# A change to a kernel

A Trainium2 kernel in raw Bass. Each change is traced through the code before it is run; then its result is given, and at the end why.

## The inputs

From the reference program:

~~~python
D_MODEL = 1024
BATCH = 1
SEQ = 256
DEPTH = 1
DEC_BATCH = 8
DEC_SEQ = 1
PAST_LEN = 2048
PAGE_SIZE = 128
D_MIX = D_MODEL
CONV_CH = D_MIX // 2
CONV_WIDTH = 31
GDN_HEADS = 4
GDN_DK = 128
GDN_DV = 128
GDN_QK = GDN_HEADS * GDN_DK
GDN_V = GDN_HEADS * GDN_DV
QKV_CH = 2 * GDN_QK + GDN_V
SHORT_CONV = 4
GDN_CHUNK = 64
N_MEM = 256
X_HEADS = 4
X_HEAD_DIM = D_MODEL // X_HEADS
N_EXPERTS = 32
TOP_K = 4
D_EXPERT = D_MODEL
SWIGLU_LIMIT = 7.0
SWIGLU_ALPHA = 1.702
NORM_EPS = 1e-6
OFF_QKV = 2 * CONV_CH
OFF_Z = OFF_QKV + QKV_CH
OFF_A = OFF_Z + GDN_V
OFF_B = OFF_A + GDN_HEADS
P_IN = OFF_B + GDN_HEADS
kernel_name = 'hymba_conformer_gdn_moe_step'
~~~

The reference program's inputs, by name, type and shape:

~~~text
x_prompt: float32 [1, 256, 1024]
mem_prompt: float32 [1, 256, 1024]
x_sample: float32 [8, 1, 1024]
state_conformer_conv: float32 [1, 8, 30, 512]
state_gdn_conv: float32 [1, 8, 3, 1536]
state_gdn: float32 [1, 8, 4, 128, 128]
cache_mem_k: float32 [1, 8, 256, 4, 256]
cache_mem_v: float32 [1, 8, 256, 4, 256]
w_in: float32 [1, 1024, 3080]
b_glu: float32 [1, 1024]
w_dw: float32 [1, 31, 512]
b_dw: float32 [1, 512]
ln_g: float32 [1, 512]
ln_b: float32 [1, 512]
w_sc: float32 [1, 4, 1536]
a_log: float32 [1, 4]
dt_bias: float32 [1, 4]
g_onorm: float32 [1, 128]
w_out: float32 [1, 1024, 1024]
g_mix: float32 [1, 1024]
g_xattn: float32 [1, 1024]
g_mem: float32 [1, 1024]
w_xq: float32 [1, 1024, 1024]
w_mk: float32 [1, 1024, 1024]
w_mv: float32 [1, 1024, 1024]
w_xo: float32 [1, 1024, 1024]
g_moe: float32 [1, 1024]
w_router: float32 [1, 1024, 32]
b_router: float32 [1, 32]
w_gu: float32 [1, 32, 1024, 2048]
b_gu: float32 [1, 32, 2048]
w_dn: float32 [1, 32, 1024, 1024]
b_dn: float32 [1, 32, 1024]
g_final: float32 [1024]
~~~

## The kernel

This version passes the check below. Parts that the changes do not touch are left out, as marked.

~~~python
import math
from contextlib import ExitStack
import concourse.bass as bass
from concourse import mybir
ALU = mybir.AluOpType
ACT = mybir.ActivationFunctionType
AX = mybir.AxisListType
F32 = mybir.dt.float32
I32 = mybir.dt.int32
U32 = mybir.dt.uint32
P = 128
def pre_moe_jobs(levels, sample_groups):
    jobs = [("x_t", c) for c in range(8)]
    jobs += [("param", 0), ("param", 1), ("mix_norm",), ("short_hist",), ("ab",), ("qkv", 0), ("ab_t",)]
    jobs += [("qkv", f) for f in range(1, 4)] + [("conv_hist", j) for j in range(2)]
    jobs += [("qkv", f) for f in range(4, 12)]
    jobs += [("z", 0), ("decay_small",)]
    jobs += [("decay_row", 0), ("decay_row", 1), ("beta_row", 0), ("beta_row", 1)]
    jobs += [("l2", f) for f in (4, 5, 6, 7, 0, 1, 2, 3)] + [("z", 1), ("kk", 0), ("kk", 1)]
    jobs += [("inv_t", 0, 0), ("inv_t", 0, 1)]
    fill = [[("z", 2)], [("v_tok", 0), ("v_tok", 1)], [("z", 3)], [("k_tok", 0), ("k_tok", 1), ("qk", 0), ("qk", 1)]]
    fill += [[(n, i)] for i in range(4) for n in ("glu_b", "glu_a")]
    for lv in range(1, levels):
        jobs += [("inv_x", lv, 0), ("inv_x", lv, 1)]
        jobs += fill.pop(0)
        jobs += [("inv_d", lv, 0), ("inv_d", lv, 1)]
        if lv < levels - 1:
            jobs += fill.pop(0)
            jobs += [("inv_t", lv, 0), ("inv_t", lv, 1)]
    for f in fill:
        jobs += f
    jobs += [("w_neg",), ("v_new", 0), ("state", 0), ("v_new", 1), ("o_t", 0), ("o_t", 1), ("state", 1)]
    jobs += [("tail_g", j) for j in range(3)] + [("tail_c",)]
    jobs += [("s_decay",), ("s_kq",), ("s_read",)] + [("mem_t", c) for c in range(8)]
    jobs += [("s_outer", g) for g in range(sample_groups)] + [("mem_norm",)]
    jobs += [("mk", t) for t in range(4)]
    jobs += [("o_norm", h) for h in range(4)]
    jobs += [("mv", 0), ("mv", 1)] + [("mk_t", j) for j in range(4)]
    jobs += [("ln_mean",), ("mv", 2), ("ln_var",), ("mv", 3)]
    jobs += [("w_out", d) for d in range(8)] + [("x_norm",)]
    jobs += [("q_s",)] + [("xq", d) for d in range(8)] + [("s_score_t",)]
    for t in range(2):
        jobs += [("score", t, 0), ("score", t, 1)]
    for t in range(2):
        jobs += [("prob_t", t, 0), ("prob_t", t, 1)]
        jobs += [("s_prob_t",)] if t == 0 else [("s_attn", 0)]
    jobs += [("attn", d) for d in range(8)] + [("s_attn", 1), ("s_attn_t",)]
    jobs += [("xo", d) for d in range(8)] + [("moe_norm",)]
    jobs += [("logits",), ("h_tok", 0), ("h_tok", 1), ("logits_t",)] + [("h_tok", i) for i in range(2, 6)]
    jobs += [("position",), ("gate_t",)]
    jobs += [("b_dn", d) for d in range(8)]
    return jobs
def bass_hymba_step(nc, a, outs):
    (x_prompt, mem_prompt, x_sample, st_conf, st_short, st_gdn, cache_k, cache_v, w_in, b_glu, w_dw, b_dw,
     ln_g, ln_b, w_sc, a_log, dt_bias, g_onorm, w_out, g_mix, g_xattn, g_mem, w_xq, w_mk, w_mv, w_xo, g_moe,
     w_router, b_router, w_gu, b_gu, w_dn, b_dn, g_final) = a
    (y_prompt, y_sample, o_conf_p, o_short_p, o_gdn_p, o_mem_k, o_mem_v, o_conf_s, o_short_s, o_gdn_s) = outs
    TP = x_prompt.shape[1]
    TS = x_sample.shape[0]
    T = TP + TS
    D = x_prompt.shape[2]
    KT = D // P
    NT = TP // P
    H = st_gdn.shape[2]
    BH = TS * H
    E = w_gu.shape[1]
    TAPS = w_dw.shape[1]
    HC = TAPS - 1
    SC = w_sc.shape[1]
    HS = SC - 1
    QF = w_sc.shape[2] // P
    CF = w_dw.shape[2] // P
    NMEM = mem_prompt.shape[1]
    XH = cache_k.shape[3]
    XD = cache_k.shape[4]
    LEVELS = 7
    SLOTS = 64
    EPS = 1e-6
    SCATTER_BANKS = (7, 6, 0, 1)
    GROUP = 4
    NG = BH // GROUP
    ROWS = [(0, 0, P), (1, P, P), (2, TP, TS)]
    with ExitStack() as ctx:
        def sb(name, shape, dt=F32):
            t = ctx.enter_context(nc.sbuf_tensor(name, shape, dt))
            return t[tuple(slice(None) for _ in shape)]
        sems = {}
        def sem(name):
            if name not in sems:
                sems[name] = ctx.enter_context(nc.semaphore(name))
            return sems[name]
        bank = [ctx.enter_context(nc.psum_tensor(f"bank{i}", [P, 512], F32)) for i in range(8)]
        JOB = {key: n for n, key in enumerate(pre_moe_jobs(LEVELS, NG))}
        N_PRE = len(JOB)
        TAIL = {key: n for n, key in enumerate([("fin_norm",)] + [("y_t", i) for i in range(6)])}
        def job(key):
            return (N_PRE + (-N_PRE) % 8 + TAIL[key]) if key in TAIL else JOB[key]
        def ps(key):
            return bank[job(key) % 8]
        def open_bank(pe, key):
            n = job(key)
            if key in TAIL:
                if TAIL[key] >= 8:
                    pe.wait_ge(sem(f"drained{n % 8}"), n // 8)
                return
            if n >= 8:
                pe.wait_ge(sem(f"drained{n % 8}"), n // 8)
        def uses(key):
            n = job(key)
            if key in TAIL:
                return sum(1 for m in range(N_PRE) if m % 8 == n % 8) + 1 + TAIL[key] // 8
            return n // 8 + 1
        def filled(ins, key):
            ins.then_inc(sem(f"filled{job(key) % 8}"), 1)
        def drained(ins, key):
            ins.then_inc(sem(f"drained{job(key) % 8}"), 1)
        def wait_filled(eng, *key):
            eng.wait_ge(sem(f"filled{job(key) % 8}"), uses(key))
        def wait_drained(eng, *key):
            eng.wait_ge(sem(f"drained{job(key) % 8}"), uses(key))
        ring = sb("ring", [P, 12, 2048])
        region_m = sb("region_m", [P, 8192])
        region_p = sb("region_p", [P, 10560])
        scratch = ring[:, 8:12, :].rearrange("p s n -> p (s n)")
        def carve(base, at, n, dims=None, **sizes):
            v = base[:, at:at + n]
            return v.rearrange(dims, **sizes) if dims else v
        ident = sb("ident", [P, P])
        tri = sb("tri", [P, P])
        tri_strict = sb("tri_strict", [P, P])
        ones = sb("ones", [P, P])
        iota = sb("iota", [P, 2 * SLOTS])
        par = sb("par", [P, 2, P])
        xT = sb("xT", [P, KT, T])
# ... lines 135 to 157 left out
        def tiles(base, at):
            return [carve(base, at + c * 512, 512, "p (h n) -> p h n", h=H) for c in range(NT)]
# ... lines 160 to 173 left out
        mk_tok = mem_tok
        mv_tok = carve(region_m, 6144, 2 * D, "p (t d) -> p t d", t=2)
        qT = carve(region_p, 0, KT * T, "p (c t) -> p c t", c=KT)
        oT = carve(region_p, 2112, KT * T, "p (c t) -> p c t", c=KT)
        probs = carve(region_p, 4224, 2048, "p (t h m) -> p t h m", t=NT, h=XH)
        pT = carve(region_p, 6272, 2048, "p (h u t) -> p h u t", h=XH, u=2)
        q_bc = carve(region_p, 8320, 2048, "p (s n) -> p s n", s=2)
        kv = [v.rearrange("p (t d) -> p t d", t=2)
              for v in [ring[:, 8 + i, :] for i in range(4)] + [region_m[:, 0:2048], region_m[:, 4096:6144]]]
        NKV = len(kv)
        s_sc = sb("s_sc", [P, 2, BH])
        s_pr = mix[0:BH, 0, 0:NMEM]
        q_s = mix[0:TS, 2:6, :].rearrange("p a b -> p (a b)")[:, 0:D]
        s_attn_rows = mix[:, 2:4, :].rearrange("p a b -> p (a b)")[:, 0:512]
        s_pT = mix[:, 6:8, :].rearrange("p a b -> p (a b)")[:, 0:2 * TS * BH].rearrange("p (m b c) -> p m b c", m=2, b=TS)
        x_sq = hT
# ... lines 190 to 195 left out
        mask = carve(region_p, 3392, 3 * E, "p (t e) -> p t e", t=3)
        gate = carve(region_p, 3488, 3 * E, "p (t e) -> p t e", t=3)
        posm = carve(region_p, 3584, 3 * E, "p (t e) -> p t e", t=3)
        neg_top = carve(region_p, 3680, 4)
        gsum = carve(region_p, 3688, 4)
        cmax = carve(region_p, 3696, 8)
        gateT = carve(region_p, 3712, T)
        sel = carve(region_p, 4000, 3 * SLOTS, "p (t s) -> p t s", t=3)
        gsel = carve(region_p, 4192, 3 * P, "p (t s) -> p t s", t=3)
        scat = carve(region_p, 4576, T)
        one_hot = carve(region_p, 4840, SLOTS)
        hg_rows = carve(region_p, 4904, 512)
        xg = carve(region_p, 5416, 512)
        xl = carve(region_p, 5928, 512)
        sg = carve(region_p, 6440, 512)
        act_rows = carve(region_p, 6952, 512)
        y_rows = carve(region_p, 7464, 512)
        hg = carve(region_p, 7976, 512, "p (c m) -> p c m", c=4)
        act_t = carve(region_p, 8488, 512, "p (c m) -> p c m", c=4)
        b_gu_sb = carve(region_m, 2048, 2 * D)
        b_dn_sb = carve(region_m, 1024, D)
        n_items_i = sb("n_items_i", [P, 1], I32)
        q_scratch = nc.dram_tensor("q_scratch", (TS, D), F32, kind="Internal").ap()
        PR = {}
# ... lines 220 to 224 left out
        PAR_ROWS = at
        DW_ROWS = TAPS * CF
        def pcol(name, i):
            return par[:, 0, PR[name] + i:PR[name] + i + 1]
        def dw(tap, f):
            return par[:, 1, tap * CF + f:tap * CF + f + 1]
# ... lines 231 to 253 left out
        def cols(w, c0):
            return w[0, :, c0:c0 + 512].rearrange("(k p) n -> p k n", p=P)
        GROUPS = [("qkv", w_in, 1024), ("qkv", w_in, 1536), ("qkv", w_in, 2048), ("z", w_in, 2560),
# ... lines 257 to 259 left out
        LAST = [("qkv", 3), ("qkv", 7), ("qkv", 11), ("z", 3), ("glu_b", 3), ("glu_a", 3), ("mk", 1), ("mk", 3),
                ("mv", 1), ("mv", 3), ("w_out", 3), ("w_out", 7), ("xq", 3), ("xq", 7), ("xo", 3), ("xo", 7)]
        def wslot(g):
            return ring[:, 2 * (g % 4):2 * (g % 4) + 2, :].rearrange("p s n -> p (s n)").rearrange(
                "p (k n) -> p k n", k=KT)
        block = ctx.enter_context(nc.Block())
        def gu_piece(e, k):
            return w_gu[0, e, k * P:(k + 1) * P, :]
        def dn_piece(e, j):
            return w_dn[0, e, 2 * j * P:2 * (j + 1) * P, :].rearrange("(t p) n -> p t n", p=P)
        @block.sync
        def _(sp):
            sp.dma_start(x_tok[:, 0:2, :], x_prompt[0].rearrange("(t p) d -> p t d", p=P)).then_inc(sem("x_in"), 16)
            sp.dma_start(x_tok[0:TS, 2, :], x_sample[:, 0, :]).then_inc(sem("x_in"), 16)
            def load_kv(i):
# ... lines 275 to 284 left out
                if i >= NKV:
                    j = i - NKV
                    if j < TS:
                        sp.wait_ge(sem("k_used"), j + 1)
                    else:
                        sp.wait_ge(sem("v_used"), j - TS + 1)
# ... lines 291 to 310 left out
            for s in (0, 1, 2, 3, 8, 9, 10, 11, 4, 5, 6, 7):
# ... lines 312 to 316 left out
                dst = ring[:, s, :] if s < 8 else ring[:, s, :].rearrange("p (t n) -> p t n", t=2)
                sp.dma_start(dst, src).then_inc(sem(f"piece{s}"), 16)
            sp.wait_ge(sem("routed"), 1)
            n = sp.value_load(n_items_i[0:1, 0:1], min_val=E, max_val=5 * E)
            with sp.Fori(1, n) as i:
                e = i % E
                for s in range(12):
                    sp.wait_ge(sem("piece_used"), 12 * i + (s - 11))
                    src = gu_piece(e, s) if s < 8 else dn_piece(e, s - 8)
                    dst = ring[:, s, :] if s < 8 else ring[:, s, :].rearrange("p (t n) -> p t n", t=2)
                    sp.dma_start(dst, src).then_inc(sem(f"piece{s}"), 16)
        @block.gpsimd
        def _(pool):
# ... lines 330 to 386 left out
                wait_drained(pool, "mv", t)
            pool.dma_start(o_mem_v[0, 0].rearrange("(t p) h d -> p t (h d)", p=P), mv_tok).then_inc(sem("mv_out"), 16)
            wait_drained(pool, "q_s")
            pool.dma_start(q_scratch, q_s).then_inc(sem("q_scratch"), 16)
            pool.wait_ge(sem("q_scratch"), 16)
            for b in range(TS):
                if b >= 2:
                    pool.wait_ge(sem("k_used"), b - 1)
                pool.dma_start(q_bc[:, b % 2, :], q_scratch[b:b + 1, :].to_broadcast([P, D])).then_inc(
                    sem(f"q_bc{b % 2}"), 16)
            for d in range(8):
                wait_drained(pool, "attn", d)
            wait_filled(pool, "s_attn", 1)
            pool.wait_ge(sem("mk_out"), 16)
            pool.wait_ge(sem("mv_out"), 16)
            pool.memset(b_gu_sb, 0.0).then_inc(sem("b_gu_zero"), 1)
            pool.wait_ge(sem("b_gu_zero"), 1)
            pool.dma_start(b_gu_sb[0:E, :], b_gu[0]).then_inc(sem("b_gu_in"), 16)
            pool.dma_start(b_dn_sb[0:E, :], b_dn[0]).then_inc(sem("b_dn_in"), 16)
            pool.wait_ge(sem("stores"), 32)
            for t, r0, m in ROWS:
                wait_drained(pool, "y_t", 2 * t)
                wait_drained(pool, "y_t", 2 * t + 1)
                dst = y_prompt[0, r0:r0 + P, :] if t < 2 else y_sample[:, 0, :]
                pool.dma_start(dst, y_out[0:m, t, :]).then_inc(sem("stores"), 16)
            pool.wait_ge(sem("stores"), 16 * 5)
        @block.tensor
        def _(pe):
            def project(key, g, f, src, width, ready=None):
                open_bank(pe, key)
                pe.wait_ge(sem(f"group{g % 4}"), 16 * (g // 4 + 1))
                w = wslot(g)
                for k in range(KT):
                    if ready is not None:
                        pe.wait_ge(sem(ready), k + 1)
                    m = pe.matmul(ps(key)[:, 0:width], w[:, k, f * P:(f + 1) * P], src[:, k, 0:width],
                                  start=(k == 0), stop=(k == KT - 1))
                filled(m, key)
            def column_sums(key, sq, n, width, ready=None):
                open_bank(pe, key)
                for k in range(n):
                    if ready is not None:
                        pe.wait_ge(sem(ready), k + 1)
                    m = pe.matmul(ps(key)[:, 0:width], ones[:, :], sq[:, k, 0:width], start=(k == 0), stop=(k == n - 1))
                filled(m, key)
            def narrow(key, w, ready):
                open_bank(pe, key)
                for k in range(KT):
                    pe.wait_ge(sem(ready), k + 1)
                    j = k % 4
                    m = pe.matmul(ps(key)[j * E:(j + 1) * E, 0:T], w[:, k, :], hT[:, k, :], start=(k < 4),
                                  stop=(k >= 4))
                filled(m, key)
            def fold_rows(key, src, n):
                open_bank(pe, key)
                wait_drained(pe, src)
                pe.wait_ge(sem("fold"), 1)
                for t, r0, m in ROWS:
                    ins = pe.matmul(ps(key)[0:m, n * t:n * t + n], folded[:, r0:r0 + m], fold[:, 0:n], start=True,
                                    stop=True)
                filled(ins, key)
            for key in sorted(JOB, key=JOB.get):
# ... lines 449 to 742 left out
                elif kind == "s_score_t":
                    open_bank(pe, key)
                    pe.wait_ge(sem("k_used"), TS)
                    for m in range(2):
                        ins = pe.transpose(ps(key)[0:BH, m * P:(m + 1) * P], s_sc[:, m, :], ident[:, :])
# ... lines 748 to 804 left out
                    pe.matmul(o[:, 2 * E:3 * E], ones[:, :], mask[:, 0, :], start=True, stop=False)
                    pe.matmul(o[:, 2 * E:3 * E], ones[:, :], mask[:, 1, :], start=False, stop=False)
                    pe.matmul(o[:, 2 * E:3 * E], tri_strict[0:TS, :], mask[0:TS, 2, :], start=False, stop=True)
                    pe.matmul(o[:, 3 * E:4 * E], ones[:, :], mask[:, 0, :], start=True, stop=False)
                    pe.matmul(o[:, 3 * E:4 * E], ones[:, :], mask[:, 1, :], start=False, stop=False)
                    filled(pe.matmul(o[:, 3 * E:4 * E], ones[0:TS, :], mask[0:TS, 2, :], start=False, stop=True), key)
                elif kind == "gate_t":
                    open_bank(pe, key)
                    pe.wait_ge(sem("gate"), 3)
                    for t, r0, m in ROWS:
                        ins = pe.transpose(ps(key)[0:E, r0:r0 + m], gate[0:m, t, :], ident[0:m, 0:m])
                    filled(ins, key)
                elif kind == "b_dn":
                    open_bank(pe, key)
                    if key[1] == 0:
                        pe.wait_ge(sem("b_dn_in"), 16)
                        wait_drained(pe, "gate_t")
                    d = key[1]
                    filled(pe.matmul(ps(key)[:, 0:T], b_dn_sb[0:E, d * P:(d + 1) * P], gateT[0:E, :], start=True,
                                     stop=True), key)
            for n in range(max(0, N_PRE - 8), N_PRE):
                pe.wait_ge(sem(f"drained{n % 8}"), n // 8 + 1)
            pe.wait_ge(sem("routed"), 1)
            n_items = pe.value_load(n_items_i[0:1, 0:1], min_val=E, max_val=5 * E)
            def halves(n, lhs, rhs0, rhs1, start, stop):
                for u, rhs in ((0, rhs0), (1, rhs1)):
                    ins = pe.matmul(bank[n][u * SLOTS:(u + 1) * SLOTS, :], lhs, rhs, start=start, stop=stop)
                return ins
            def gather(i):
                pe.wait_ge(sem("sel_ready"), i + 1)
                pe.wait_ge(sem("hg_rows_ready"), i + 1)
                for t, r0, m in ROWS:
                    ins = halves(2, sel[0:m, t, :], h_tok[0:m, t, 0:512], h_tok[0:m, t, 512:1024], t == 0, t == 2)
                ins.then_inc(sem("gathered"), 1)
            def turn(n, dst_bank, s):
                for c in range(4):
                    ins = pe.transpose(bank[dst_bank][:, c * P:(c + 1) * P], n[:, c * P:(c + 1) * P], ident[:, :])
                ins.then_inc(sem(s), 1)
            def turn_gathered(i):
                pe.wait_ge(sem("hg_rows_ready"), i + 2)
                pe.wait_ge(sem("hg_ready"), i + 1)
                turn(hg_rows, 3, "hg_t")
            def turn_gates(i):
                pe.wait_ge(sem("gsel_ready"), i + 1)
                pe.wait_ge(sem("scat_added"), 8 * i + 1)
                for t, r0, m in ROWS:
                    ins = pe.transpose(bank[6][:, r0:r0 + m], gsel[0:m, t, :], ident[0:m, 0:m])
                ins.then_inc(sem("scat_t"), 1)
            def scatter(i):
                pe.wait_ge(sem("scat_sb"), i + 1)
                pe.wait_ge(sem("y_ready"), i + 1)
                for n in range(8):
                    u, c = n % 2, n // 2
                    if n >= 4:
                        pe.wait_ge(sem("scat_added"), 8 * i + (n - 2))
                    pe.matmul(bank[SCATTER_BANKS[n % 4]][:, 0:T], y_rows[u * SLOTS:(u + 1) * SLOTS, c * P:(c + 1) * P],
                              scat[u * SLOTS:(u + 1) * SLOTS, :], start=True, stop=True).then_inc(
                        sem("scattered"), 1)
            gather(0)
            turn_gathered(0)
            with pe.Fori(0, n_items) as i:
                pe.wait_ge(sem("one_hot"), i + 1)
                pe.wait_ge(sem("gu_read"), i + 1)
                pe.wait_ge(sem("scat_added"), 8 * i + 1)
                for n in range(2):
                    halves(n, one_hot, b_gu_sb[:, n * D:n * D + 512], b_gu_sb[:, n * D + 512:n * D + 1024], True, False)
                pe.wait_ge(sem("hg_ready"), i + 2)
                for k in range(8):
                    pe.wait_ge(sem(f"piece{k}"), 16 * i + 16)
                    x_k = hg[:, k % 4, (k // 4) * SLOTS:(k // 4 + 1) * SLOTS]
                    for n in range(2):
                        ins = halves(n, x_k, ring[:, k, n * D:n * D + 512], ring[:, k, n * D + 512:n * D + 1024],
                                     False, k == 7)
                    ins.then_inc(sem("piece_used"), 1)
                turn_gates(i)
# ... lines 880 to 885 left out
                for j in range(4):
                    pe.wait_ge(sem(f"piece{8 + j}"), 16 * i + 16)
                    for v in range(2):
                        f = 2 * j + v
                        w = ring[:, 8 + j, v * D:(v + 1) * D]
                        ins = halves(5, act_t[:, f % 4, (f // 4) * SLOTS:(f // 4 + 1) * SLOTS], w[:, 0:512],
                                     w[:, 512:1024], f == 0, f == 7)
                    ins.then_inc(sem("piece_used"), 1)
            turn_gates(n_items)
            scatter(n_items)
            open_bank(pe, ("fin_norm",))
            pe.wait_ge(sem("hg_ready"), n_items + 2)
            column_sums(("fin_norm",), x_sq, KT, T, "x4_sq")
            for i in range(6):
                key = ("y_t", i)
                t, hf = divmod(i, 2)
                _, r0, m = ROWS[t]
                open_bank(pe, key)
                for u in range(4):
# ... lines 905 to 908 left out
        def _(act):
            def load(dst, src, s):
                act.dma_start(dst, src).then_inc(sem(s), 16)
            for name, w, n in (("mix", g_mix, 8), ("xattn", g_xattn, 8), ("mem", g_mem, 8), ("moe", g_moe, 8),
                               ("b_glu", b_glu, 8), ("b_dw", b_dw, CF), ("ln_g", ln_g, CF), ("ln_b", ln_b, CF),
# ... lines 914 to 925 left out
            load(br_bc, b_router[0:1, :].to_broadcast([P, E]), "wr_in")
            chain = [0]
            def link(ins):
                chain[0] += 1
                ins.then_inc(sem("act_step"), 1)
                act.wait_ge(sem("act_step"), chain[0])
            def squares(src, wait, s, width, dst=None):
                for k in range(KT):
                    wait(k)
                    act.activation((mix_sq if dst is None else dst)[:, k, 0:width], src[:, k, 0:width],
                                   ACT.Square).then_inc(sem(s), 1)
            def inv_root(key, width, scale):
                wait_filled(act, *key)
                link(act.activation(rn[:, 1, 0:width], ps(key)[:, 0:width], ACT.Ln, bias=eps_t[:, 0:1], scale=scale))
                drained(act.activation(rn[:, 0, 0:width], rn[:, 1, 0:width], ACT.Exp, scale=-0.5), key)
                wait_drained(act, *key)
            act.wait_ge(sem("const"), 1)
            act.preload_act_table(ACT.Ln)
            squares(xT, lambda k: wait_drained(act, "x_t", k), "x_sq", T)
            inv_root(("mix_norm",), T, 1.0 / D)
            def softplus_parts():
                act.wait_ge(sem("dt_sum"), 1)
                link(act.activation(ta, tt_, ACT.Abs))
                link(act.activation(ta, ta, ACT.Exp, scale=-1.0))
                link(act.activation(ta, ta, ACT.Ln, bias=eps_t[:, 2:3]))
                link(act.activation(ealog, alog, ACT.Exp))
                act.activation(eb, ab[:, :, 4:8], ACT.Exp, scale=-1.0).then_inc(sem("softplus"), 1)
            def silu_qkv(f):
                act.wait_ge(sem("qkv_conv"), f + 1)
                act.activation(qkv[:, f, :], qkv[:, f, :], ACT.Silu).then_inc(sem("qkv_silu"), 1)
# ... lines 956 to 967 left out
            def z_copy(i):
                wait_filled(act, "z", i)
                drained(act.copy(zg[:, i, :], ps(("z", i))[:, 0:T]), ("z", i))
# ... lines 971 to 996 left out
            def glu_gate(i):
                wait_filled(act, "glu_b", i)
                if i >= 2:
                    wait_drained(act, "glu_a", i - 2)
                drained(act.activation(sig[:, i % 2, :], ps(("glu_b", i))[:, 0:T], ACT.Sigmoid,
                                       bias=pcol("b_glu", CF + i)), ("glu_b", i))
# ... lines 1003 to 1049 left out
            def mv_copy(j):
                hf, t = divmod(j, 2)
                wait_filled(act, "mv", j)
                drained(act.copy(mv_tok[:, t, hf * 512:(hf + 1) * 512], ps(("mv", j))[:, :]), ("mv", j))
# ... lines 1054 to 1071 left out
            mv_copy(3)
            squares(xT, lambda k: wait_drained(act, "w_out", k), "x2_sq", T, x_sq)
            inv_root(("x_norm",), T, 1.0 / D)
            wait_filled(act, "q_s")
# ... lines 1076 to 1082 left out
            act.wait_ge(sem("s_neg_max"), 1)
            act.wait_ge(sem("q_scratch"), 16)
            act.activation(s_pr, ps(("s_score_t",))[0:BH, 0:NMEM], ACT.Exp, scale=XD ** -0.5, bias=smx[0:BH, 0:1],
                           accum_out=smx[0:BH, 1:2]).then_inc(sem("s_exp"), 1)
# ... lines 1087 to 1103 left out
            drained(act.copy(s_attn_rows, ps(("s_attn", 0))[:, :]), ("s_attn", 0))
            squares(xT, lambda k: wait_drained(act, "xo", k), "x3_sq", T, x_sq)
            inv_root(("moe_norm",), T, 1.0 / D)
            act.preload_act_table(ACT.Exp)
            wait_filled(act, "logits")
            drained(act.copy(folded, ps(("logits",))[:, 0:T]), ("logits",))
            for i in range(6):
# ... lines 1111 to 1113 left out
                drained(act.copy(h_tok[0:m, t, hf * 512:(hf + 1) * 512], ps(("h_tok", i))[0:m, :]), ("h_tok", i))
                if i == 3:
                    act.wait_ge(sem("top8"), 1)
                    for t2 in range(3):
                        act.activation(gate[:, t2, :], lg[:, t2, 0:E], ACT.Exp, bias=neg_top[:, t2:t2 + 1]).then_inc(
                            sem("gate_exp"), 1)
            wait_filled(act, "gate_t")
            drained(act.copy(gateT[0:E, :], ps(("gate_t",))[0:E, 0:T]), ("gate_t",))
            act.wait_ge(sem("routed"), 1)
            n_items = act.value_load(n_items_i[0:1, 0:1], min_val=E, max_val=5 * E)
            def scatter_matrix(i):
                act.wait_ge(sem("scat_t"), i + 1)
                act.copy(scat, bank[6][:, 0:T]).then_inc(sem("scat_sb"), 1)
            def gathered_rows(i):
                act.wait_ge(sem("gathered"), i + 1)
                act.copy(hg_rows, bank[2][:, :]).then_inc(sem("hg_rows_ready"), 1)
            def gathered_columns(i):
                act.wait_ge(sem("hg_t"), i + 1)
                act.copy(hg.rearrange("p c m -> p (c m)"), bank[3][:, :]).then_inc(sem("hg_ready"), 1)
            act.preload_act_table(ACT.Sigmoid)
            gathered_rows(0)
            gathered_columns(0)
            with act.Fori(0, n_items) as i:
# ... lines 1137 to 1140 left out
                act.wait_ge(sem("act_turned"), i + 1)
                act.copy(act_t.rearrange("p c m -> p (c m)"), bank[4][:, :]).then_inc(sem("act_t_ready"), 1)
                gathered_columns(i + 1)
                act.wait_ge(sem("piece_used"), 12 * i + 12)
                act.copy(y_rows, bank[5][:, :]).then_inc(sem("y_ready"), 1)
            scatter_matrix(n_items)
            act.preload_act_table(ACT.Ln)
            act.wait_ge(sem("scat_added"), 8 * n_items + 9)
            squares(xT, lambda k: None, "x4_sq", T, x_sq)
            inv_root(("fin_norm",), T, 1.0 / D)
            for i in range(6):
                t, hf = divmod(i, 2)
                m = ROWS[t][2]
                wait_filled(act, "y_t", i)
                drained(act.copy(y_out[0:m, t, hf * 512:(hf + 1) * 512], ps(("y_t", i))[0:m, :]), ("y_t", i))
        @block.vector
        def _(dve):
            chain = [0]
            def link(ins):
                chain[0] += 1
                ins.then_inc(sem("dve_step"), 1)
                dve.wait_ge(sem("dve_step"), chain[0])
            def scale_rows(key, dst, src, gain, s, width):
                wait_drained(dve, *key)
                for k in range(KT):
                    dve.scalar_tensor_tensor(out=dst[:, k, 0:width], in0=src[:, k, 0:width], scalar=pcol(gain, k),
                                             in1=rn[:, 0, 0:width], op0=ALU.mult, op1=ALU.mult).then_inc(sem(s), 1)
            dve.memset(u_raw[:, :, 0:HS], 0.0)
            dve.memset(glu[:, :, 0:HC], 0.0)
# ... lines 1170 to 1173 left out
            for i in range(2):
                n = PAR_ROWS if i == 0 else DW_ROWS
                wait_filled(dve, "param", i)
                drained(dve.tensor_copy(par[:, i, 0:n], ps(("param", i))[:, 0:n]), ("param", i))
            dve.tensor_reduce(fold, ident[:, :].rearrange("p (c n) -> p n c", n=E), AX.X, ALU.add).then_inc(
                sem("fold"), 1)
            wait_drained(dve, "param", 1)
# ... lines 1181 to 1191 left out
            wait_drained(dve, "ab_t")
            dve.tensor_tensor(tt_, ab[:, :, 0:4], dtb.unsqueeze(1).to_broadcast([P, 3, H]), ALU.add).then_inc(
                sem("dt_sum"), 1)
            def conv_short(f):
# ... lines 1196 to 1215 left out
            def gates():
                dve.wait_ge(sem("softplus"), 1)
                link(dve.scalar_tensor_tensor(out=tt_, in0=tt_, scalar=0.0, in1=ta, op0=ALU.max, op1=ALU.add))
                dve.scalar_tensor_tensor(out=g_log, in0=tt_, scalar=-1.0,
                                         in1=ealog.unsqueeze(1).to_broadcast([P, 3, H]), op0=ALU.mult,
                                         op1=ALU.mult).then_inc(sem("g_log"), 1)
                dve.wait_ge(sem("g_log"), 1)
                link(dve.tensor_scalar(eb, eb, 1.0, None, ALU.add))
                link(dve.reciprocal(beta, eb))
# ... lines 1225 to 1228 left out
            for c in range(NT):
                dve.tensor_tensor(inv_x[c], tri[:, :].unsqueeze(1).to_broadcast([P, H, P]),
                                  g_log[:, c, :].unsqueeze(2).to_broadcast([P, H, P]), ALU.mult).then_inc(
                    sem("decay_row"), 1)
            for c in range(NT):
# ... lines 1234 to 1257 left out
            def unit_vectors(n, fs):
                dve.wait_ge(sem("inv_len"), n)
                for f in fs:
                    dve.tensor_tensor(qkv[:, f, :], qkv[:, f, :], inv_len[:, f, :], ALU.mult).then_inc(
                        sem("unit"), 1)
            unit_vectors(1, range(H, 2 * H))
            def per_head(v, c):
                return v[:, 4 * c:4 * c + 4].unsqueeze(2).to_broadcast([P, H, P])
            def by_head(key):
                return ps(key)[:, :].rearrange("p (h n) -> p h n", h=H)
# ... lines 1268 to 1398 left out
            wait_drained(dve, "ln_var")
            dve.tensor_tensor(conv, conv, rn[:, 0, :].unsqueeze(1).to_broadcast([P, CF, T]), ALU.mult).then_inc(
                sem("ln_scaled"), 1)
            dve.wait_ge(sem("z_silu"), 1)
            dve.tensor_tensor(mix[:, H:2 * H, :], mix[:, H:2 * H, :], zg, ALU.mult).then_inc(sem("mix_gdn"), 1)
            def add_to_x(kind, d):
                wait_filled(dve, kind, d)
                drained(dve.tensor_tensor(xT[:, d, :], xT[:, d, :], ps((kind, d))[:, 0:T], ALU.add), (kind, d))
            for d in range(8):
                add_to_x("w_out", d)
            wait_drained(dve, "w_out", 7)
            scale_rows(("x_norm",), hT, xT, "xattn", "h_xattn", T)
            dve.memset(s_pT, 0.0).then_inc(sem("s_pT_zero"), 1)
            for b in range(TS):
                dve.wait_ge(sem(f"kv{b % NKV}"), 16 * (b // NKV + 1))
                dve.wait_ge(sem(f"q_bc{b % 2}"), 16 * (b // 2 + 1))
                for m in range(2):
                    for h in range(XH):
                        kb = kv[b % NKV][:, m, h * XD:(h + 1) * XD]
                        ins = dve.tensor_tensor_reduce(kb, kb, q_bc[:, b % 2, h * XD:(h + 1) * XD], 1.0, 0.0,
                                                       ALU.mult, ALU.add, s_sc[:, m, b * XH + h:b * XH + h + 1])
                ins.then_inc(sem("k_used"), 1)
            wait_filled(dve, "s_score_t")
            link(dve.tensor_reduce(smx[0:BH, 0:1], ps(("s_score_t",))[0:BH, 0:NMEM], AX.X, ALU.max))
            dve.tensor_scalar(smx[0:BH, 0:1], smx[0:BH, 0:1], -XD ** -0.5, None, ALU.mult).then_inc(
                sem("s_neg_max"), 1)
            dve.wait_ge(sem("s_exp"), 1)
            drained(dve.reciprocal(smx[0:BH, 2:3], smx[0:BH, 1:2]), ("s_score_t",))
            wait_drained(dve, "s_score_t")
            dve.tensor_scalar(s_pr, s_pr, smx[0:BH, 2:3], None, ALU.mult).then_inc(sem("s_probs"), 1)
            for t in range(2):
                for hp in range(2):
                    wait_filled(dve, "score", t, hp)
                    c = 4 * t + 2 * hp
                    link(dve.tensor_reduce(nmx[:, c:c + 2], ps(("score", t, hp))[:, :].rearrange(
                        "p (h m) -> p h m", h=2), AX.X, ALU.max))
                    dve.tensor_scalar(nmx[:, c:c + 2], nmx[:, c:c + 2], -XD ** -0.5, None, ALU.mult).then_inc(
                        sem("neg_max"), 1)
            for t in range(2):
                for hp in range(2):
# ... lines 1439 to 1441 left out
                    for u in range(2):
                        dve.tensor_scalar(probs[:, t, 2 * hp + u, :], probs[:, t, 2 * hp + u, :],
                                          srec[:, c + u:c + u + 1], None, ALU.mult).then_inc(sem("probs"), 1)
            wait_filled(dve, "s_prob_t")
            dve.wait_ge(sem("s_pT_zero"), 1)
# ... lines 1447 to 1459 left out
                c = (d % 4) * P + (d // 4) * BH + d // 2
                part = [ps(("s_attn_t",))[:, c + m * 2 * BH:c + m * 2 * BH + BH - XH + 1:XH] for m in range(2)]
                dve.tensor_copy(oT[:, d, TP:T], part[0]).then_inc(sem("s_o_first"), 1)
                dve.wait_ge(sem("s_o_first"), d + 1)
                ins = dve.tensor_tensor(oT[:, d, TP:T], oT[:, d, TP:T], part[1], ALU.add)
            drained(ins, ("s_attn_t",))
            for d in range(8):
                add_to_x("xo", d)
            wait_drained(dve, "xo", 7)
            scale_rows(("moe_norm",), hT, xT, "moe", "h_moe", T)
            dve.memset(lg, 0.0)
            link(dve.memset(key8, -1e38))
            link(dve.memset(lg[:, :, E:E + 4], -1e38))
# ... lines 1473 to 1478 left out
            for t in range(3):
                link(dve.max(top8[:, t, :], lg[:, t, 0:E]))
            dve.tensor_scalar(neg_top[:, 0:3], top8[:, :, 0], -1.0, None, ALU.mult).then_inc(sem("top8"), 1)
            link(dve.tensor_copy(key8[:, :, 0:4], top8[:, :, 0:4]))
            for t in range(3):
# ... lines 1484 to 1490 left out
            for t in range(3):
                dve.tensor_scalar(gate[:, t, :], gate[:, t, :], gsum[:, t:t + 1], None, ALU.mult).then_inc(
                    sem("gate"), 1)
            wait_filled(dve, "position")
            pp = ps(("position",))
            link(dve.scalar_tensor_tensor(out=posm, in0=pp[:, 0:3 * E].rearrange("p (t e) -> p t e", t=3), scalar=1.0,
# ... lines 1497 to 1499 left out
            drained(dve.tensor_reduce(cmax[:, 0:1], pp[:, 3 * E:4 * E], AX.X, ALU.max), ("position",))
            wait_drained(dve, "position")
            link(dve.tensor_scalar(cmax[:, 1:2], cmax[:, 0:1], float(SLOTS), 1.0, ALU.is_gt, ALU.add))
            for b in range(2, 5):
                link(dve.scalar_tensor_tensor(out=cmax[:, b:b + 1],
                                              in0=cmax[:, 0:1], scalar=float(SLOTS * b), in1=cmax[:, b - 1:b],
                                              op0=ALU.is_gt, op1=ALU.add))
            dve.tensor_scalar(n_items_i[:, :], cmax[:, 4:5], float(E), None, ALU.mult).then_inc(sem("routed"), 1)
            for d in range(8):
                add_to_x("b_dn", d)
            for i in range(6):
                wait_drained(dve, "h_tok", i)
            dve.wait_ge(sem("routed"), 1)
            dve.wait_ge(sem("gate"), 3)
            n_items = dve.value_load(n_items_i[0:1, 0:1], min_val=E, max_val=5 * E)
            dve.memset(y_rows, 0.0).then_inc(sem("y_ready"), 1)
            dve.memset(hg_rows, 0.0).then_inc(sem("hg_rows_ready"), 1)
            dve.memset(hg, 0.0).then_inc(sem("hg_ready"), 1)
            dve.memset(xl, 0.0).then_inc(sem("gu_read"), 1)
            dve.memset(act_t, 0.0).then_inc(sem("scat_added"), 1)
            def select(e, i):
                for t in range(3):
                    ins = dve.tensor_scalar(sel[:, t, :], iota[:, 0:SLOTS], posm[:, t, bass.ds(e, 1)], None,
                                            ALU.is_equal)
                ins.then_inc(sem("sel_ready"), 1)
            def select_gates(e, i):
                for t in range(3):
                    ins = dve.tensor_scalar(gsel[:, t, :], iota[:, :], posm[:, t, bass.ds(e, 1)],
                                            gate[:, t, bass.ds(e, 1)], ALU.is_equal, ALU.mult)
                ins.then_inc(sem("gsel_ready"), 1)
            def add_rows(i):
                for n in range(8):
                    u, c = n % 2, n // 2
                    d = 4 * u + c
                    dve.wait_ge(sem("scattered"), 8 * i + (n + 1))
                    dve.tensor_tensor(xT[:, d, :], xT[:, d, :], bank[SCATTER_BANKS[n % 4]][:, 0:T], ALU.add).then_inc(
                        sem("scat_added"), 1)
            def expert_column(e):
                dve.tensor_copy(one_hot, ident[:, bass.ds(e, 1)].to_broadcast([P, SLOTS])).then_inc(sem("one_hot"), 1)
            select(0, 0)
            expert_column(0)
            with dve.Fori(0, n_items) as i:
# ... lines 1542 to 1550 left out
                dve.wait_ge(sem("piece_used"), 12 * i + 8)
                dve.tensor_scalar(xg, bank[0][:, :], 7.0, None, ALU.min).then_inc(sem("glu_clipped"), 1)
                dve.tensor_scalar(xl, bank[1][:, :], 7.0, -7.0, ALU.min, ALU.max).then_inc(sem("gu_read"), 1)
                dve.wait_ge(sem("gu_read"), i + 2)
                dve.wait_ge(sem("glu_clipped"), i + 1)
                dve.scalar_tensor_tensor(out=xl, in0=xl, scalar=1.0, in1=xg, op0=ALU.add,
                                         op1=ALU.mult).then_inc(sem("glu_step"), 1)
                dve.wait_ge(sem("glu_step"), i + 1)
                dve.wait_ge(sem("sigmoid"), i + 1)
                dve.tensor_tensor(act_rows, xl, sg, ALU.mult).then_inc(sem("act_ready"), 1)
                expert_column(nxt)
                add_rows(i)
            select_gates((n_items + (E - 1)) % E, n_items)
            add_rows(n_items)
            dve.wait_ge(sem("scat_added"), 8 * n_items + 9)
            scale_rows(("fin_norm",), hT, xT, "final", "h_fin", T)
_INS = ["x_prompt", "mem_prompt", "x_sample", "state_conformer_conv", "state_gdn_conv", "state_gdn", "cache_mem_k",
# ... lines 1568 to 1570 left out
_OUTS = [(1, 256, 1024), (8, 1, 1024), (1, 1, 30, 512), (1, 1, 3, 1536), (1, 1, 4, 128, 128), (1, 1, 256, 4, 256),
         (1, 1, 256, 4, 256), (1, 8, 30, 512), (1, 8, 3, 1536), (1, 8, 4, 128, 128)]
def kernel(**inputs):
# ... lines 1574 to 1579 left out
    for name in _INS:
        v = _np.ascontiguousarray(inputs[name])
        arrays[f"in_{name}"] = v
        args.append(nc.dram_tensor(f"in_{name}", v.shape, _mybir.dt.from_np(v.dtype), kind="ExternalInput").ap())
    outs = [nc.dram_tensor(f"out_{i}", s, _mybir.dt.float32, kind="ExternalOutput").ap()
# ... lines 1585 to 1589 left out
~~~

## The check

Each version is built for the chip and then run in the instruction-level simulator with its race detector on. The run must end, and the outputs must be finite and agree with the reference within bounds. A version can fail by a data race, a semaphore race, a deadlock, NaN or inf, wrong values, a read of memory that it has not written, or a refusal by the build. The simulator fills memory that was never written with NaN and refuses most reads of bytes that still belong to an earlier tile.

## Change 1, to the kernel above

~~~diff
--- before.py
+++ after.py
@@ -47,8 +47,7 @@
     jobs += [("attn", d) for d in range(8)] + [("s_attn", 1), ("s_attn_t",)]
     jobs += [("xo", d) for d in range(8)] + [("moe_norm",)]
     jobs += [("logits",), ("h_tok", 0), ("h_tok", 1), ("logits_t",)] + [("h_tok", i) for i in range(2, 6)]
-    jobs += [("position",), ("gate_t",)]
-    jobs += [("b_dn", d) for d in range(8)]
+    jobs += [("position",)]
     return jobs
 def bass_hymba_step(nc, a, outs):
     (x_prompt, mem_prompt, x_sample, st_conf, st_short, st_gdn, cache_k, cache_v, w_in, b_glu, w_dw, b_dw,
@@ -77,6 +76,7 @@
     SLOTS = 64
     EPS = 1e-6
     SCATTER_BANKS = (7, 6, 0, 1)
+    ADD_ORDER = [4 * (n % 2) + n // 2 for n in range(8)]
     GROUP = 4
     NG = BH // GROUP
     ROWS = [(0, 0, P), (1, P, P), (2, TP, TS)]
@@ -177,7 +177,7 @@
         oT = carve(region_p, 2112, KT * T, "p (c t) -> p c t", c=KT)
         probs = carve(region_p, 4224, 2048, "p (t h m) -> p t h m", t=NT, h=XH)
         pT = carve(region_p, 6272, 2048, "p (h u t) -> p h u t", h=XH, u=2)
-        q_bc = carve(region_p, 8320, 2048, "p (s n) -> p s n", s=2)
+        q_bc = carve(region_p, 6272, 4096, "p (s n) -> p s n", s=4)
         kv = [v.rearrange("p (t d) -> p t d", t=2)
               for v in [ring[:, 8 + i, :] for i in range(4)] + [region_m[:, 0:2048], region_m[:, 4096:6144]]]
         NKV = len(kv)
@@ -199,7 +199,6 @@
         neg_top = carve(region_p, 3680, 4)
         gsum = carve(region_p, 3688, 4)
         cmax = carve(region_p, 3696, 8)
-        gateT = carve(region_p, 3712, T)
         sel = carve(region_p, 4000, 3 * SLOTS, "p (t s) -> p t s", t=3)
         gsel = carve(region_p, 4192, 3 * P, "p (t s) -> p t s", t=3)
         scat = carve(region_p, 4576, T)
@@ -390,17 +389,18 @@
             pool.dma_start(q_scratch, q_s).then_inc(sem("q_scratch"), 16)
             pool.wait_ge(sem("q_scratch"), 16)
             for b in range(TS):
-                if b >= 2:
-                    pool.wait_ge(sem("k_used"), b - 1)
-                pool.dma_start(q_bc[:, b % 2, :], q_scratch[b:b + 1, :].to_broadcast([P, D])).then_inc(
-                    sem(f"q_bc{b % 2}"), 16)
+                if b >= 4:
+                    pool.wait_ge(sem("k_used"), b - 3)
+                pool.dma_start(q_bc[:, b % 4, :], q_scratch[b:b + 1, :].to_broadcast([P, D])).then_inc(
+                    sem(f"q_bc{b % 4}"), 16)
             for d in range(8):
                 wait_drained(pool, "attn", d)
             wait_filled(pool, "s_attn", 1)
             pool.wait_ge(sem("mk_out"), 16)
             pool.wait_ge(sem("mv_out"), 16)
-            pool.memset(b_gu_sb, 0.0).then_inc(sem("b_gu_zero"), 1)
-            pool.wait_ge(sem("b_gu_zero"), 1)
+            pool.memset(b_gu_sb, 0.0)
+            pool.memset(b_dn_sb, 0.0).then_inc(sem("biases_zero"), 1)
+            pool.wait_ge(sem("biases_zero"), 1)
             pool.dma_start(b_gu_sb[0:E, :], b_gu[0]).then_inc(sem("b_gu_in"), 16)
             pool.dma_start(b_dn_sb[0:E, :], b_dn[0]).then_inc(sem("b_dn_in"), 16)
             pool.wait_ge(sem("stores"), 32)
@@ -422,12 +422,12 @@
                     m = pe.matmul(ps(key)[:, 0:width], w[:, k, f * P:(f + 1) * P], src[:, k, 0:width],
                                   start=(k == 0), stop=(k == KT - 1))
                 filled(m, key)
-            def column_sums(key, sq, n, width, ready=None):
+            def column_sums(key, sq, n, width, ready=None, order=range(KT)):
                 open_bank(pe, key)
-                for k in range(n):
+                for i, k in enumerate(order[:n]):
                     if ready is not None:
-                        pe.wait_ge(sem(ready), k + 1)
-                    m = pe.matmul(ps(key)[:, 0:width], ones[:, :], sq[:, k, 0:width], start=(k == 0), stop=(k == n - 1))
+                        pe.wait_ge(sem(ready), i + 1)
+                    m = pe.matmul(ps(key)[:, 0:width], ones[:, :], sq[:, k, 0:width], start=(i == 0), stop=(i == n - 1))
                 filled(m, key)
             def narrow(key, w, ready):
                 open_bank(pe, key)
@@ -808,20 +808,6 @@
                     pe.matmul(o[:, 3 * E:4 * E], ones[:, :], mask[:, 0, :], start=True, stop=False)
                     pe.matmul(o[:, 3 * E:4 * E], ones[:, :], mask[:, 1, :], start=False, stop=False)
                     filled(pe.matmul(o[:, 3 * E:4 * E], ones[0:TS, :], mask[0:TS, 2, :], start=False, stop=True), key)
-                elif kind == "gate_t":
-                    open_bank(pe, key)
-                    pe.wait_ge(sem("gate"), 3)
-                    for t, r0, m in ROWS:
-                        ins = pe.transpose(ps(key)[0:E, r0:r0 + m], gate[0:m, t, :], ident[0:m, 0:m])
-                    filled(ins, key)
-                elif kind == "b_dn":
-                    open_bank(pe, key)
-                    if key[1] == 0:
-                        pe.wait_ge(sem("b_dn_in"), 16)
-                        wait_drained(pe, "gate_t")
-                    d = key[1]
-                    filled(pe.matmul(ps(key)[:, 0:T], b_dn_sb[0:E, d * P:(d + 1) * P], gateT[0:E, :], start=True,
-                                     stop=True), key)
             for n in range(max(0, N_PRE - 8), N_PRE):
                 pe.wait_ge(sem(f"drained{n % 8}"), n // 8 + 1)
             pe.wait_ge(sem("routed"), 1)
@@ -862,6 +848,8 @@
                         sem("scattered"), 1)
             gather(0)
             turn_gathered(0)
+            pe.wait_ge(sem("b_gu_in"), 16)
+            pe.wait_ge(sem("b_dn_in"), 16)
             with pe.Fori(0, n_items) as i:
                 pe.wait_ge(sem("one_hot"), i + 1)
                 pe.wait_ge(sem("gu_read"), i + 1)
@@ -870,6 +858,9 @@
                     halves(n, one_hot, b_gu_sb[:, n * D:n * D + 512], b_gu_sb[:, n * D + 512:n * D + 1024], True, False)
                 pe.wait_ge(sem("hg_ready"), i + 2)
                 for k in range(8):
+                    if k == 4:
+                        pe.wait_ge(sem("y_ready"), i + 1)
+                        halves(5, one_hot, b_dn_sb[:, 0:512], b_dn_sb[:, 512:1024], True, False)
                     pe.wait_ge(sem(f"piece{k}"), 16 * i + 16)
                     x_k = hg[:, k % 4, (k // 4) * SLOTS:(k // 4 + 1) * SLOTS]
                     for n in range(2):
@@ -889,13 +880,13 @@
                         f = 2 * j + v
                         w = ring[:, 8 + j, v * D:(v + 1) * D]
                         ins = halves(5, act_t[:, f % 4, (f // 4) * SLOTS:(f // 4 + 1) * SLOTS], w[:, 0:512],
-                                     w[:, 512:1024], f == 0, f == 7)
+                                     w[:, 512:1024], False, f == 7)
                     ins.then_inc(sem("piece_used"), 1)
             turn_gates(n_items)
             scatter(n_items)
             open_bank(pe, ("fin_norm",))
             pe.wait_ge(sem("hg_ready"), n_items + 2)
-            column_sums(("fin_norm",), x_sq, KT, T, "x4_sq")
+            column_sums(("fin_norm",), x_sq, KT, T, "x4_sq", ADD_ORDER)
             for i in range(6):
                 key = ("y_t", i)
                 t, hf = divmod(i, 2)
@@ -929,8 +920,8 @@
                 chain[0] += 1
                 ins.then_inc(sem("act_step"), 1)
                 act.wait_ge(sem("act_step"), chain[0])
-            def squares(src, wait, s, width, dst=None):
-                for k in range(KT):
+            def squares(src, wait, s, width, dst=None, order=range(KT)):
+                for k in order:
                     wait(k)
                     act.activation((mix_sq if dst is None else dst)[:, k, 0:width], src[:, k, 0:width],
                                    ACT.Square).then_inc(sem(s), 1)
@@ -1117,8 +1108,6 @@
                     for t2 in range(3):
                         act.activation(gate[:, t2, :], lg[:, t2, 0:E], ACT.Exp, bias=neg_top[:, t2:t2 + 1]).then_inc(
                             sem("gate_exp"), 1)
-            wait_filled(act, "gate_t")
-            drained(act.copy(gateT[0:E, :], ps(("gate_t",))[0:E, 0:T]), ("gate_t",))
             act.wait_ge(sem("routed"), 1)
             n_items = act.value_load(n_items_i[0:1, 0:1], min_val=E, max_val=5 * E)
             def scatter_matrix(i):
@@ -1145,8 +1134,8 @@
                 act.copy(y_rows, bank[5][:, :]).then_inc(sem("y_ready"), 1)
             scatter_matrix(n_items)
             act.preload_act_table(ACT.Ln)
-            act.wait_ge(sem("scat_added"), 8 * n_items + 9)
-            squares(xT, lambda k: None, "x4_sq", T, x_sq)
+            squares(xT, lambda k: act.wait_ge(sem("scat_added"), 8 * n_items + (2 + ADD_ORDER.index(k))), "x4_sq", T,
+                    x_sq, ADD_ORDER)
             inv_root(("fin_norm",), T, 1.0 / D)
             for i in range(6):
                 t, hf = divmod(i, 2)
@@ -1411,11 +1400,11 @@
             dve.memset(s_pT, 0.0).then_inc(sem("s_pT_zero"), 1)
             for b in range(TS):
                 dve.wait_ge(sem(f"kv{b % NKV}"), 16 * (b // NKV + 1))
-                dve.wait_ge(sem(f"q_bc{b % 2}"), 16 * (b // 2 + 1))
+                dve.wait_ge(sem(f"q_bc{b % 4}"), 16 * (b // 4 + 1))
                 for m in range(2):
                     for h in range(XH):
                         kb = kv[b % NKV][:, m, h * XD:(h + 1) * XD]
-                        ins = dve.tensor_tensor_reduce(kb, kb, q_bc[:, b % 2, h * XD:(h + 1) * XD], 1.0, 0.0,
+                        ins = dve.tensor_tensor_reduce(kb, kb, q_bc[:, b % 4, h * XD:(h + 1) * XD], 1.0, 0.0,
                                                        ALU.mult, ALU.add, s_sc[:, m, b * XH + h:b * XH + h + 1])
                 ins.then_inc(sem("k_used"), 1)
             wait_filled(dve, "s_score_t")
@@ -1463,6 +1452,11 @@
                 dve.wait_ge(sem("s_o_first"), d + 1)
                 ins = dve.tensor_tensor(oT[:, d, TP:T], oT[:, d, TP:T], part[1], ALU.add)
             drained(ins, ("s_attn_t",))
+            dve.memset(y_rows, 0.0).then_inc(sem("y_ready"), 1)
+            dve.memset(hg_rows, 0.0).then_inc(sem("hg_rows_ready"), 1)
+            dve.memset(hg, 0.0).then_inc(sem("hg_ready"), 1)
+            dve.memset(xl, 0.0).then_inc(sem("gu_read"), 1)
+            dve.memset(act_t, 0.0).then_inc(sem("scat_added"), 1)
             for d in range(8):
                 add_to_x("xo", d)
             wait_drained(dve, "xo", 7)
@@ -1505,18 +1499,11 @@
                                               in0=cmax[:, 0:1], scalar=float(SLOTS * b), in1=cmax[:, b - 1:b],
                                               op0=ALU.is_gt, op1=ALU.add))
             dve.tensor_scalar(n_items_i[:, :], cmax[:, 4:5], float(E), None, ALU.mult).then_inc(sem("routed"), 1)
-            for d in range(8):
-                add_to_x("b_dn", d)
             for i in range(6):
                 wait_drained(dve, "h_tok", i)
             dve.wait_ge(sem("routed"), 1)
             dve.wait_ge(sem("gate"), 3)
             n_items = dve.value_load(n_items_i[0:1, 0:1], min_val=E, max_val=5 * E)
-            dve.memset(y_rows, 0.0).then_inc(sem("y_ready"), 1)
-            dve.memset(hg_rows, 0.0).then_inc(sem("hg_rows_ready"), 1)
-            dve.memset(hg, 0.0).then_inc(sem("hg_ready"), 1)
-            dve.memset(xl, 0.0).then_inc(sem("gu_read"), 1)
-            dve.memset(act_t, 0.0).then_inc(sem("scat_added"), 1)
             def select(e, i):
                 for t in range(3):
                     ins = dve.tensor_scalar(sel[:, t, :], iota[:, 0:SLOTS], posm[:, t, bass.ds(e, 1)], None,
@@ -1529,8 +1516,7 @@
                 ins.then_inc(sem("gsel_ready"), 1)
             def add_rows(i):
                 for n in range(8):
-                    u, c = n % 2, n // 2
-                    d = 4 * u + c
+                    d = ADD_ORDER[n]
                     dve.wait_ge(sem("scattered"), 8 * i + (n + 1))
                     dve.tensor_tensor(xT[:, d, :], xT[:, d, :], bank[SCATTER_BANKS[n % 4]][:, 0:T], ALU.add).then_inc(
                         sem("scat_added"), 1)
~~~

### Trace

**Step 1. The diff in order.**
- `pre_moe_jobs`: `gate_t` and the eight `b_dn` jobs go, so N_PRE falls by 9 and tail job numbers are recomputed.
- `ADD_ORDER`: a list, [0, 4, 1, 5, 2, 6, 3, 7].
- `q_bc`: from `region_p` 8320, two slots, to 6272, four slots (ends at 10368).
- `gateT` (3712..) removed.
- Pool: `q_bc` loop modulo 4; a memset of `b_dn_sb` added; `b_gu_zero` becomes `biases_zero`.
- `column_sums`: an `order` argument.
- PE: `gate_t` and `b_dn` branches removed; waits on `b_gu_in` and `b_dn_in` before the loop; bias matmuls into bank 5 at k == 4; down projection starts with False.
- PE tail: `fin_norm` sums in `ADD_ORDER`.
- ACT: `squares` takes `order`; `gateT` copy removed; the final squares wait per chunk on `scat_added`.
- DVE: `q_bc` modulo 4; five memsets moved ahead of the `xo` adds; `b_dn` adds removed; `add_rows` indexes `ADD_ORDER`.

**Step 2. Job list and removed waits.** `gate_t` had a fill, a drain by ACT and a wait by `b_dn`; all three are removed. `b_dn` had its fill on PE and its drain in `add_to_x`; both are gone. PE's final waits `for n in range(max(0, N_PRE - 8), N_PRE)` follow the new N_PRE. `uses` for the tail also counts from N_PRE. Counts agree.

**Step 3. `q_bc` slots.** For b = 0..3 Pool writes without a wait. For b = 4 it waits `k_used` >= 1, so batch 0 has been read; for b = 7 it waits >= 4, so batch 3 has been read. DVE waits `16 * (b // 4 + 1)`: 16 for b = 0..3, 32 for 4..7. Each slot semaphore has one DMA in flight, because the reuse wait implies that DVE saw the earlier 16. Consistent.

The new range 6272..8320 coincides with `pT`. Is `pT` written while `q_bc` is still read? The `pT` transposes need `probs`, which DVE scales only after its whole K loop, so the writes come later. Occupants of 6272..8320 before `q_s` are partly declared in omitted lines 135 to 173; that cannot be settled here.

**Step 4. Bias memsets on Pool.** `pool.memset(b_gu_sb, 0.0)` has no increment, and the second memset increments `biases_zero`. Each Q7 core finishes its share of the first before starting the second, and the second's completion needs all eight cores, so the DMAs follow both. `b_dn_sb` is `region_m` 1024..2048, inside `kv[4]`; the same `wait_filled(pool, "s_attn", 1)` precedes it as preceded the old load. All 128 partitions of `b_dn_sb` are zero or loaded, which the K = 128 matmul with `one_hot` requires. Written before its first read: PE waits `b_dn_in` >= 16.

**Step 5. Bias in bank 5.** Iteration 0: `y_ready` >= 1 comes from the memset. Iteration i: >= i + 1 needs the ACT copy of bank 5 from iteration i - 1, so the previous contents were read. The bias has start True on partitions 0..63 and 64..127, which are separate quadrants; `first_mm` clears its own quadrants only. The 16 later matmuls use start False, so they add.

Could `one_hot` be overwritten meanwhile? DVE calls `expert_column(nxt)` after `piece_used` >= 12i + 8, the completion of k = 7, later in PE order than the bias matmul. Ordered. The value matches too: each selected row gains the bias, then `gsel` weights it by its gate, giving the former gate-times-bias sum.

**Step 6. Moved memsets.** `hg_rows` (4904) and `xl` (5928..6440) overlap `probs` and `pT`; `y_rows` and `hg` overlap `pT` and `q_bc`; `act_t` (8488..9000) overlaps `q_bc`. They follow DVE's reads of the `s_attn_t` bank, which PE fills after all `attn` matmuls; matmuls complete in program order, so the reads of `pT` and `probs` are over. The `q_bc` reads are earlier on DVE, and its wait for the `s_score_t` fill, which PE gives after `k_used` >= TS, covers them. The exact wait on `s_attn_t` lies in lines 1447 to 1459, left out. Semaphore totals do not change, one initial increment each.

**Step 7. Final squares against the adds.** After the memset and n_items rounds, `scat_added` is 8·n_items + 1. Add n of the last round raises it to 8·n_items + 2 + n. ACT's wait is `8 * n_items + (2 + ADD_ORDER.index(k))`: for k = 0 it is +2, for k = 4 it is +3, for k = 7 it is +9. So each square reads an `xT` chunk already added. The PE sums use the same order, with `x4_sq` >= i + 1. Positional arguments match the signatures. SBUF is ordered; the PSUM bank remains to be tested.

**Step 8. Which bank does `fin_norm` write?** `job` gives N_PRE + (-N_PRE) % 8 + 0, a multiple of 8, so `ps(("fin_norm",))` is bank 0. `SCATTER_BANKS = (7, 6, 0, 1)` puts scatters n = 2 and n = 6 in bank 0 too, and DVE reads it in `add_rows`.

Does `open_bank` hold PE back? For a tail key: `if TAIL[key] >= 8` is false for 0, so it returns with no wait. `pe.wait_ge(sem("hg_ready"), n_items + 2)` is about ACT's copy of bank 3, not the adds.

Trace the end. In `scatter(n_items)` n = 4..7 wait `scat_added` >= 8·n_items + (n - 2), up to +5 at n = 7. That proves adds 0..3 done. PE then goes to `column_sums`, whose first matmul waits `x4_sq` >= 1. ACT gives that after add 0 and one square. The matmul overwrites bank 0, columns 0..T-1, with start True.

Add n = 6 waits only `scattered` >= 8·n_items + 7, which PE's seventh scatter gives, and reads `bank[0][:, 0:T]`. It raises the count to +8. Nothing between scatter 7 and the first sum waits for +8. Formerly ACT waited +9 before any square, which ordered all adds ahead of the first sum; the diff removes that wait.

Thus PE may overwrite bank 0 while add 6 has not read it. Only the sum at i = 6 waits for the square of chunk 3, and hence for add 6; sums i = 0..5 do not.

**Step 9. Forecast.** The PE write of `fin_norm` and the DVE read of add 6 share bank 0, all quadrants, and no semaphore orders them. The Trainium skill's PSUM page says that the hardware does not arbitrate a TensorE write against a VectorE read of one bank and quadrant. The missing order exists on every run, since n_items is at least E and the tail always executes. Wrong values would be a consequence on some timings, but the unordered access is met first. No earlier certain fault was found in the printed lines. The forecast is a data race on PSUM bank 0.

Verdict before the run: it fails with a data race (chance of passing: 4 in 100).

### Result

The version failed with a data race.

~~~text
PsumBankConflict: PSUM bank conflict (core 0): DVE READ(bank0) and the earlier PE WRITE(bank0) both use PSUM bank 0, partitions 0-31, and nothing orders them: the earlier instruction is PE instruction #3607 and engine DVE is only synchronized with PE instructions through #3603.
Prior Instruction I-2361 :  PE Matmult wait:S[x4_sq]>=3 out=[dt.float32@bank0_set:[[512, 128], [1, 264]]] in=[dt.float32@hT_set+264:[[2112, 128], [1, 264]], dt.float32@ones_set:[[128, 128], [1, 128]]] start_tensor_calc=False stop_tensor_calc=False tile_size=(128, 128) tile_position=(0, 0) 
Current Instruction I-4271 : DVE TensorTensor wait:S[scattered]>=R[DVE_tmp_4268] out=[dt.float32@xT_set+792:[[2112, 128], [1, 264]]] in=[dt.float32@xT_set+792:[[2112, 128], [1, 264]], dt.float32@bank0_set:[[512, 128], [1, 264]]] op=AluOpType.add  update:S[scat_added]++1
~~~

## Trying a fix

Step 8 found this fault. The earlier PE write waiting `x4_sq` >= 3 is sum i = 2; the DVE read updating `xT_set+792`, chunk 3, is add n = 6. Both use `bank0`. PE must wait for `scat_added` 8·n_items + 8, add 6's count, before the first sum.

~~~diff
--- before.py
+++ after.py
@@ -887,4 +887,5 @@
             open_bank(pe, ("fin_norm",))
             pe.wait_ge(sem("hg_ready"), n_items + 2)
+            pe.wait_ge(sem("scat_added"), 8 * n_items + 8)
             column_sums(("fin_norm",), x_sq, KT, T, "x4_sq", ADD_ORDER)
             for i in range(6):
~~~

The memset gives 1, the rounds 8·n_items and final adds 0 to 6 seven more, so the wait holds PE until add 6 has read bank 0. Both scatters feeding adds 6 and 7 are already issued, so no cycle arises. Squares keep their per-chunk waits. Add 7 uses bank 1, and `y_t` writes there likely wait for `h_fin`, after it. The remaining risk is wrong values from the bias move or a later fault in omitted lines; that seems small. Chance of passing: 92 in 100.

The patched version passed the check.

The run confirms that waiting for `scat_added` 8·n_items + 8 lets the checked program pass; the patched version was not run on a chip. The patch cures the fault. It gives up the overlap of the sums with adds up to n = 6, while the squares keep their per-chunk waits. A tail bank outside `SCATTER_BANKS` would be another place to mend. That `y_t` waits for `h_fin` was a guess at left-out lines. The order with add 7 does not need it: the `y_t` work comes later in PE's program than the sum at i = 7, which waits for `x4_sq` >= 8 and so follows add 7.

## Why change 1 failed

The deciding rule comes from the Trainium skill's PSUM page: two engines using one bank and quadrant need an order between them. Before the change, ACT waited for `8 * n_items + 9` before any final square, so every sum followed every add, although `open_bank` itself gave no wait.

The result on a chip could be wrong, depending on timing: overlapping accesses can raise `PSUM_COLLISION` and read wrong data, and a bank already overwritten would give add 6 a partial norm sum (not run).

The trace in hindsight. Step 8 decided it, through the bank number, the missing wait in `open_bank` and the wait of add 6. Its "Only the sum at i = 6" needs one addition: the sum at i = 7, which waits for `x4_sq` >= 8, also follows add 6. Sums i = 0..5 remain free of it, so the forecast holds.

Steps 3 and 6 left doubts on omitted lines: earlier occupants of 6272..8320, and the exact `s_attn_t` wait. The patched version keeps those parts and passes, which settles them for the simulator only. The trace named no second fault, and the run showed none.

To carry over. When one late wait for all additions is replaced by a wait per chunk, list every PSUM bank that the released work reads or writes and check that each access by another engine to the same bank and quadrant is still ordered against it, besides the chunk's own SBUF data.
